# A change to a kernel

A Trainium2 kernel in Tile. Each change is traced through the code before it is run; then its result is given, and at the end why.

## The inputs

From the reference program:

~~~python
D_MODEL = 1024
BATCH = 1
SEQ = 2048
DEPTH = 1
GRID_W = 64
CTX_LEN = 256
SSD_HEAD_DIM = 64
D_SSD = D_MODEL
SSD_HEADS = D_SSD // SSD_HEAD_DIM
D_STATE = 128
D_CONV = 5
CHUNK = 128
D_POOL = D_MODEL
POOL_WINDOWS = (2, 4, 8, 16)
N_POOL_GROUPS = len(POOL_WINDOWS)
POOL_GROUP_DIM = D_POOL // N_POOL_GROUPS
D_MIX = D_SSD + D_POOL
D_XBC = D_SSD + 2 * D_STATE
D_IN_PROJ = D_SSD + D_XBC + 2 * SSD_HEADS + D_POOL
D_FF = ((8 * D_MODEL // 3 + 255) // 256) * 256
DEEPNORM_ALPHA = (2 * DEPTH) ** 0.25
DEEPNORM_BETA = (8 * DEPTH) ** -0.25
LN_EPS = 1e-5
kernel_name = 'hybrid_ssd_pool_deepnorm_dit_block'
_first_inputs = setup_inputs
_narrow_inputs = setup_inputs
~~~

The reference program's inputs, by name, type and shape:

~~~text
x: float32 [1, 2048, 1024]
c: float32 [1, 1024]
ctx: float32 [1, 256, 1024]
c_ctx: float32 [1024]
emb_ln_g: float32 [1024]
emb_ln_b: float32 [1024]
w_ada: float32 [1, 1024, 6144]
b_ada: float32 [1, 6144]
in_proj: float32 [1, 1024, 3360]
conv_w: float32 [1, 5, 1280]
conv_b: float32 [1, 1280]
dt_bias: float32 [1, 2, 16]
a_log: float32 [1, 2, 16]
d_skip: float32 [1, 16]
ssd_norm_g: float32 [1, 1024]
pool_w: float32 [1, 4, 256, 256]
pool_scale: float32 [1, 1024]
w_out: float32 [1, 2048, 1024]
ln1_g: float32 [1, 1024]
ln1_b: float32 [1, 1024]
w_gate: float32 [1, 1024, 2816]
w_up: float32 [1, 1024, 2816]
w_down: float32 [1, 2816, 1024]
ln2_g: float32 [1, 1024]
ln2_b: float32 [1, 1024]
~~~

## The kernel

This version passes the check below. Parts that the changes do not touch are left out, as marked.

~~~python
import math
from contextlib import ExitStack
import concourse.bass as bass
import concourse.tile as tile
from concourse import mybir
from concourse._compat import with_exitstack
F32 = mybir.dt.float32
F32R = mybir.dt.float32r
I32 = mybir.dt.int32
AF = mybir.ActivationFunctionType
ALU = mybir.AluOpType
P = 128
D = 1024
KB = D // P
T = 2048
NCH = T // P
TC = 256
NCC = TC // P
H = 16
HD = 64
DFF = 2816
NFF = DFF // P
EPS = 1e-5
ALPHA = 2.0 ** 0.25
O_X, O_B, O_C, O_DT, O_U = 1024, 2048, 2176, 2304, 2336
WINDOWS = (2, 4, 8, 16)
ROWS, COLS = 32, 64
@with_exitstack
def hybrid_block_kernel(ctx: ExitStack, tc: tile.TileContext, a: dict, out: bass.AP, dbg=None):
    nc = tc.nc
    mult, add, sub, amin = ALU.mult, ALU.add, ALU.subtract, ALU.min
# ... lines 32 to 40 stand in the diff
        return pmm.tile([P, 512], F32, tag="mm", name="mm")
    def ps_tr():
        return ptr.tile([P, 512], F32, tag="tr", name="tr")
    def ps_ss():
        return pss.tile([P, 512], F32, tag="ss", name="ss")
    def load(dst, src):
        nc.sync.dma_start(dst, src)
    def store(dst, src):
        nc.sync.dma_start(dst, src)
    def f32(ap):
        return ap.bitcast(F32)
    def mm(ps, lhsT, rhs, start, stop):
        nc.tensor.matmul(ps, lhsT=lhsT, rhs=rhs, start=start, stop=stop)
    def mm3(ps, lh, ll, rh, rl, nk, first=True, last=True):
        for k in range(nk):
            mm(ps, lh(k), rh(k), first and k == 0, False)
            mm(ps, lh(k), rl(k), False, False)
            mm(ps, ll(k), rh(k), False, last and k == nk - 1)
    def rsqrt(v, n, tag, eng=None):
        eng = eng or nc.vector
        i = small.tile([P, n], I32, tag=tag + "i", name=tag + "i")
        r = small.tile([P, n], F32, tag=tag + "r", name=tag + "r")
# ... lines 63 to 69 stand in the diff
            eng.tensor_tensor(out=r, in0=r, in1=t, op=mult)
        return r
    def ln_stats(x, st, mv):
        nc.vector.bn_stats(out=st[:, 0, :], in_=x[:, 0:512])
        nc.vector.bn_stats(out=st[:, 1, :], in_=x[:, 512:1024])
        nc.vector.bn_aggr(out=mv, in_=st)
    con = cst.tile([P, 6 * P], F32, name="con")
    load(con, a["consts"][:, 0:6 * P])
    ident, m_ui, m_li, m_us, m_ls, m_one = (con[:, i * P:(i + 1) * P] for i in range(6))
    vrow = small.tile([P, P], F32, tag="vrow", name="vrow", bufs=1)
    nc.gpsimd.memset(vrow, 0.0)
    r0 = 0
    for name, n in (("emb_ln_g", 8), ("emb_ln_b", 8), ("ln1_g", 8), ("ln1_b", 8), ("pool_scale", 8),
                    ("ssd_norm_g", 8), ("conv_b", 10), ("conv_w", 50)):
        src = a[name]
# ... lines 85 to 94 left out
    load(hv[:, 32:64], a["a_log"].rearrange("o a b -> (o a b)").partition_broadcast(P))
    load(hv[:, 64:80], a["d_skip"].rearrange("o a -> (o a)").partition_broadcast(P))
    dskip = hv[:, 64:80]
    cvec = small.tile([P, 2, 8], F32, tag="cvec", name="cvec", bufs=1)
    load(cvec[:, 0, :], a["c"].rearrange("o (p k) -> p (o k)", p=P))
    load(cvec[:, 1, :], a["c_ctx"].rearrange("(p k) -> p k", p=P))
    sil = cst.tile([P, 8, 32], F32, name="sil")
    nc.gpsimd.memset(sil, 0.0)
    nc.scalar.activation(out=sil[:, :, 0:2], in_=cvec.rearrange("p r k -> p k r"), func=AF.Silu)
    aneg = cst.tile([P, 32], F32, name="aneg")
    nc.scalar.activation(out=aneg, in_=hv[:, 32:64], func=AF.Exp)
    nc.vector.tensor_scalar(out=aneg, in0=aneg, scalar1=-1.0, scalar2=None, op0=mult)
    xbc_d = dram.tile([T, D + P], F32, name="xbc_d")
# ... lines 108 to 119 stand in the diff
    def ada_rows(g, wpool, kq, bufs):
        brow = wpool.tile([P, 512], F32, tag="brow", name="brow", bufs=1)
        nc.gpsimd.memset(brow, 0.0)
        for q in range(4):
            c0 = g * 2048 + q * 512
            load(brow[32 * q:32 * q + 2, :], b_ada[:, c0:c0 + 512].rearrange("o n -> (o n)").partition_broadcast(2))
        ps = ps_mm()
        for kk in range(0, KB, kq):
            ws = []
            for q in range(4):
                c0 = g * 2048 + q * 512
                w = wpool.tile([P, kq, 512], F32, tag="wada", name="wada", bufs=bufs)
                load(w, w_ada[:, kk:kk + kq, c0:c0 + 512])
                ws.append(w)
            for k in range(kq):
                for q in range(4):
                    mm(ps[32 * q:32 * q + 32, :], sil[:, kk + k, :], ws[q][:, k, :],
                       kk + k == 0, kk + k == KB - 1)
        rows = wpool.tile([P, 512], F32, tag="rows", name="rows", bufs=1)
        nc.vector.tensor_tensor(out=rows, in0=ps, in1=brow, op=add)
        return rows
    def ada_cols(rows, q0, nq, dst):
        pt = ps_tr()
        for b in range(4):
            nc.tensor.transpose(pt[:, b * P:(b + 1) * P], rows[:, b * P:(b + 1) * P], ident)
        view = pt.rearrange("p (b q x) -> p b q x", b=4, q=4)
        for r in range(2):
            nc.vector.tensor_copy(dst[:, r].rearrange("p s (q b) -> p b (s q) ", b=4),
                                  view[:, :, q0:q0 + nq, r])
    mod1 = cst.tile([P, 2, 2, 8], F32, name="mod1")
    modA = cst.tile([P, 2, 8], F32, name="modA")
    modB = cst.tile([P, 2, 8], F32, name="modB")
    stat = cst.tile([P, NCH, 2], F32, name="stat")
    coef_d = dram.tile([P, 5, NCH, 32], F32, name="coef_d")
    hf0 = dram.tile([P, D], F32, name="hf0")
    hb0 = dram.tile([P, D], F32, name="hb0")
    def ln_h(src, nt, t0, r, tp, HT, LT, keep):
        st = small.tile([P, 4, 2, 6], F32, tag="st", name="st")
        mv = small.tile([P, 4, 2], F32, tag="mv", name="mv")
        ve = small.tile([P, 4], F32, tag="ve", name="ve")
        xs = []
        for i in range(nt):
            x = tp.tile([P, D], F32, tag="lnx", name="lnx", bufs=4)
            load(x, src[t0 + i * P:t0 + (i + 1) * P, :])
            ln_stats(x, st[:, i], mv[:, i])
            xs.append(x)
        nc.vector.tensor_scalar(out=ve[:, 0:nt], in0=mv[:, 0:nt, 1], scalar1=EPS, scalar2=None, op0=add)
        rs = rsqrt(ve[:, 0:nt], nt, f"rs{nt}")
        if keep:
            c0 = t0 // P
# ... lines 170 to 185 stand in the diff
        raw = wp.tile([P, KB, P], F32, tag="wraw", name="wraw", bufs=2)
        load(raw, in_proj[:, :, c0:c0 + P])
        wh = wp.tile([P, KB, P], F32R, tag="wh", name="wh", bufs=2)
        wl = wp.tile([P, KB, P], F32R, tag="wl", name="wl", bufs=2)
        nc.scalar.copy(wh, raw)
        nc.gpsimd.tensor_tensor(out=wl, in0=raw, in1=f32(wh), op=sub)
        return wh, wl
    def load_wdt(wp):
        raw = wp.tile([P, KB, 32], F32, tag="dtraw", name="dtraw", bufs=1)
        load(raw, in_proj[:, :, O_DT:O_DT + 32])
        wd = wp.tile([P, KB, P], F32R, tag="wdt", name="wdt", bufs=1)
        nc.vector.memset(f32(wd)[:, :, 64:P], 0.0)
        nc.scalar.copy(wd[:, :, 0:32], raw)
        nc.vector.tensor_tensor(out=wd[:, :, 32:64], in0=raw, in1=f32(wd[:, :, 0:32]), op=sub)
        return wd
    def proj(w, HT, LT, n):
        ps = ps_mm()
        wh, wl = w
        mm3(ps[:, 0:n], lambda k: wh[:, k, :], lambda k: wl[:, k, :], lambda k: HT[:, k, :], lambda k: LT[:, k, :], KB)
        return ps
    def proj_dt(wd, HT, LT, nt, tp, dst):
        n = nt * P
        ps = ps_mm()
# ... lines 209 to 213 left out
        pt = ps_tr()
# ... lines 215 to 222 left out
        bias = hv[:, 0:32].unsqueeze(1).broadcast_to([P, n, 32])
# ... lines 224 to 266 left out
    def heads(ap):
        return ap.rearrange("p (h d) -> p h d", d=HD)
    def bch(ap, n=H, m=HD):
        return ap.unsqueeze(2).broadcast_to([P, n, m])
    def add_state(hn, hp, dec, xw, bt):
        if hp is not None:
            nc.vector.tensor_tensor(out=heads(hn), in0=heads(hp), in1=bch(dec), op=mult)
        for g in range(2):
            ps = ps_ss()
            mm(ps, bt, xw[:, g * 512:(g + 1) * 512], True, True)
            s = slice(g * 512, (g + 1) * 512)
            if hp is not None:
                nc.vector.tensor_tensor(out=hn[:, s], in0=hn[:, s], in1=ps, op=add)
            else:
                nc.vector.tensor_copy(hn[:, s], ps)
# ... lines 282 to 285 left out
    HT = [hpa.tile([P, KB, 512], F32R, name=f"HT{i}") for i in range(2)]
    LT = [hpa.tile([P, KB, 512], F32R, name=f"LT{i}") for i in range(2)]
    sw = ExitStack()
    wp = sw.enter_context(pool("wp", "right"))
    sc = ExitStack()
    cvp = sc.enter_context(pool("cvp", "right"))
    dtv = cvp.tile([P, NCH, 32], F32, name="dtv")
# ... lines 293 to 295 left out
        rows = ada_rows(0, adp, 2, 8)
# ... lines 297 to 309 left out
        wd = load_wdt(cx)
# ... lines 311 to 313 left out
        for blk in (8, 0, 1, 2, 3, 4, 5, 6, 7):
# ... lines 315 to 325 left out
        for dr, order, dst in ((0, (0, 1), hf0), (1, (1, 0), hb0)):
# ... lines 327 to 337 left out
    def conv_main(st, s, ps, blk):
        raw = st.pop("raw", None)
        if raw is None:
            raw = cvp.tile([P, 518], F32, tag="raw", name="raw", bufs=4)
# ... lines 342 to 344 left out
            nxt = cvp.tile([P, 518], F32, tag="raw", name="raw", bufs=4)
# ... lines 346 to 352 left out
        t0 = 512 * s - 2
# ... lines 354 to 358 left out
        pt = ps_tr()
# ... lines 360 to 369 left out
        else:
            nc.scalar.copy(tk, pt.rearrange("p (i x) -> p i x", x=P))
            store(xbc_d[t0:t0 + 512, cols].rearrange("(i p) n -> p i n", p=P), tk)
        if s == 3:
            pe = ps_tr()
            nc.tensor.transpose(pe[0:2, 0:P], cv[:, 512:514], ident)
            te = cvp.tile([2, P], F32, tag="te", name="te", bufs=2)
            nc.scalar.copy(te, pe[0:2, 0:P])
            store(xbc_d[T - 2:T, cols], te)
    wdt = load_wdt(cvp)
    w8, w9 = load_w(wp, O_X + 8 * P), load_w(wp, O_X + 9 * P)
    st8, st9 = {}, {}
    for s in range(4):
        ln_h(x_in, 4, s * 512, 0, lnp, HT[s], LT[s], True)
        proj_dt(wdt, HT[s], LT[s], 4, cvp, dtv[:, 4 * s:4 * s + 4, :])
# ... lines 385 to 398 stand in the diff
            for i, t in enumerate((dtv, acum, eac, wend, cdec)):
                store(coef_d[:, i], t)
            for g in range(4):
                pt = ps_tr()
                nc.tensor.transpose(pt[:, 0:P], acum[:, 4 * g:4 * g + 4, :].rearrange("p c h -> p (c h)"), ident)
# ... lines 404 to 410 stand in the diff
    psct = pl.tile([P, 4 * 96], F32, name="psct")
    load(psct, a["consts"][:, 6 * P:])
    psc = psct.rearrange("p (w x) -> p w x", w=4)
    def pool_block(u, w, ci):
        m = w // 2
        rs, cs = psc[:, ci, 0:32], psc[:, ci, 32:96]
        u3 = u.rearrange("p (r c) -> p r c", c=COLS)
        V = nc.vector
        def buf():
            return pl.tile([P, 3072], F32, tag="T", name="T", bufs=2)
# ... lines 421 to 426 left out
        def tt(o, x, y):
# ... lines 428 to 453 left out
        for lo, hi in ((0, m), (33 - m, 32)):
# ... lines 455 to 461 left out
        while k < w:
            b = buf()
            if 2 * k == w:
                nxt = rowv(b)[:, 0:32]
                tt(nxt, cur[:, :, 8 - m:72 - m], cur[:, :, 8 - m + k:72 - m + k])
            else:
                nxt = colv(b)
                n = 64 + 2 * m - 2 * k
                tt(nxt[:, :, 8 - m:8 - m + n], cur[:, :, 8 - m:8 - m + n], cur[:, :, 8 - m + k:8 - m + k + n])
            cur = nxt
            k *= 2
        for lo, hi in ((0, m), (65 - m, 64)):
            if lo < hi:
# ... lines 475 to 481 stand in the diff
            ps = proj(w, HT[s], LT[s], 512)
            nc.scalar.copy(u[:, s * 512:(s + 1) * 512], ps)
# ... lines 484 to 521 stand in the diff
    nc.vector.scalar_tensor_tensor(out=A2, in0=mod2[:, 0, 1], scalar=1.0, in1=v_l1g, op0=add, op1=mult)
    nc.vector.scalar_tensor_tensor(out=B2, in0=mod2[:, 0, 1], scalar=1.0, in1=v_l1b, op0=add, op1=mult)
    nc.vector.tensor_tensor(out=B2, in0=B2, in1=mod2[:, 0, 0], op=add)
# ... lines 525 to 533 stand in the diff
    with pool("w2p") as w2p:
        g1b = w2p.tile([P, D], F32, name="g1b")
        load(g1b, g_d[0, :].partition_broadcast(P))
        W2H = [w2p.tile([P, D], F32R, name=f"W2H{k}") for k in range(KB)]
        W2L = [w2p.tile([P, D], F32R, name=f"W2L{k}") for k in range(KB)]
        with pool("w2s") as w2s:
            pw = w2s.tile([P, 8, 256], F32, name="pw")
            load(pw, a["pool_w"].rearrange("o g (b p) n -> p (o g b) n", p=P))
            for g in range(4):
# ... lines 543 to 554 left out
                for ob in range(2):
                    pt = ps_tr()
# ... lines 557 to 583 left out
        hb = bp.tile([P, D], F32, tag="hb", name="hb", bufs=2)
        load(hb, hb0)
        for c in range(NCH - 1, -1, -1):
            rows_c = slice(c * P, (c + 1) * P)
            store(hb_d[rows_c, :], hb)
            if c > 0:
                xt = bp.tile([P, D + P], F32, tag="xt", name="xt", bufs=2)
                load(xt, xbc_d[rows_c, :])
                nc.gpsimd.tensor_tensor(out=heads(xt[:, 0:D]), in0=heads(xt[:, 0:D]), in1=bch(wend[:, c, H:2 * H]), op=mult)
                hn = bp.tile([P, D], F32, tag="hb", name="hb", bufs=2)
                add_state(hn, hb, cdec[:, c, H:2 * H], xt[:, 0:D], xt[:, D:D + P])
                hb = hn
            dh, dl = [], []
            for q in range(2):
                d = bp.tile([P, 4, P], F32, tag="d", name="d", bufs=3)
                load(d, dp_d[q * 512:(q + 1) * 512, rows_c].rearrange("(k p) t -> p k t", p=P))
                dh.append(bp.tile([P, 4, P], F32R, tag="dh", name="dh", bufs=3))
                dl.append(bp.tile([P, 4, P], F32R, tag="dl", name="dl", bufs=3))
# ... lines 602 to 608 left out
            for nh in range(2):
                n = slice(nh * 512, (nh + 1) * 512)
                ps = ps_mm()
                mm3(ps, lambda k: dh[k // 4][:, k % 4, :], lambda k: dl[k // 4][:, k % 4, :], lambda k: W2H[k][:, n], lambda k: W2L[k][:, n], KB)
                nc.vector.tensor_tensor(out=x[:, n], in0=x[:, n], in1=ps, op=add)
            store(base_d[rows_c, :], x)
            if c >= NCH - KB:
                k = NCH - 1 - c
                raw = bp.tile([P, D], F32, tag="bx", name="wyraw", bufs=2)
                load(raw, w_out[:, k, :])
                nc.vector.scalar_tensor_tensor(out=raw, in0=raw, scalar=v_ng[:, k:k + 1], in1=g1b, op0=mult, op1=mult)
                nc.scalar.copy(WyH[k], raw)
# ... lines 621 to 711 stand in the diff
            ln_stats(bs, st, mv)
# ... lines 713 to 719 stand in the diff
                    nc.tensor.transpose(pt[:, k * P:(k + 1) * P], bs[:, (4 * g + k) * P:(4 * g + k + 1) * P], ident)
# ... lines 721 to 817 stand in the diff
def _consts():
    import numpy as np
    i = np.arange(P)
    k, m = i[:, None], i[None, :]
    mats = [k == m, k <= m, k >= m, k < m, k > m, np.ones((P, P))]
    c = np.zeros((P, 6 * P + 4 * 96), np.float32)
    for n, t in enumerate(mats):
        c[:, n * P:(n + 1) * P] = t
    for n, w in enumerate(WINDOWS):
# ... lines 827 to 831 left out
def kernel(**inputs):
# ... lines 833 to 836 left out
    arrays, args = {}, {}
    for name in _INS:
        v = np.ascontiguousarray(inputs[name])
        arrays[f"in_{name}"] = v
        args[name] = nc.dram_tensor(f"in_{name}", v.shape, mybir.dt.from_np(v.dtype), kind="ExternalInput").ap()
    arrays["in_consts"] = _consts()
    args["consts"] = nc.dram_tensor("in_consts", arrays["in_consts"].shape, F32, kind="ExternalInput").ap()
# ... lines 844 to 848 left out
~~~

## The check

Each version is built for the chip and then run in the instruction-level simulator with its race detector on. The run must end, and the outputs must be finite and agree with the reference within bounds. A version can fail by a data race, a semaphore race, a deadlock, NaN or inf, wrong values, a read of memory that it has not written, or a refusal by the build. The simulator fills memory that was never written with NaN and refuses most reads of bytes that still belong to an earlier tile. Tile gives a tile its slot at its first write; tiles of one tag take their slots in the order in which the code first writes them, while other ready work may be reordered; a deadlock over slots is found when the kernel is built. The race detector takes semaphore waits and drains, with what follows from them, as order. Queue order serves between TensorE's matmuls and transposes, except in the row-tile case below; on another engine it does not order a compute instruction's write after an earlier compute instruction's read, whatever the distance. It also counts as data races, when nothing orders them, two engines on one PSUM bank and 32-partition quadrant, reads included; two matmuls from different row tiles of one tiling mode into one bank and quadrant; and two Pool instructions in which different Q7 cores both read or both write the same 16 partitions, the cores being counted from each operand's start partition. A wait on an engine's compute instruction covers its earlier compute instructions. Most reads of SBUF or PSUM bytes last written under another tensor's name are refused, padding included.

## Change 1, to the kernel above

~~~diff
--- before.py
+++ after.py
@@ -32,9 +32,10 @@
     dram = ctx.enter_context(tc.tile_pool(name="dram", bufs=1, space=bass.MemoryType.DRAM))
     cst = ctx.enter_context(tc.tile_pool(name="cst", bufs=1))
     small = ctx.enter_context(tc.tile_pool(name="small", bufs=2))
-    pmm = ctx.enter_context(tc.tile_pool(name="pmm", bufs=4, space=bass.MemoryType.PSUM))
-    ptr = ctx.enter_context(tc.tile_pool(name="ptr", bufs=2, space=bass.MemoryType.PSUM))
-    pss = ctx.enter_context(tc.tile_pool(name="pss", bufs=2, space=bass.MemoryType.PSUM))
+    psm = ExitStack()
+    pmm = psm.enter_context(tc.tile_pool(name="pmm", bufs=4, space=bass.MemoryType.PSUM, reuse_waits="tile"))
+    ptr = psm.enter_context(tc.tile_pool(name="ptr", bufs=2, space=bass.MemoryType.PSUM, reuse_waits="tile"))
+    pss = psm.enter_context(tc.tile_pool(name="pss", bufs=2, space=bass.MemoryType.PSUM, reuse_waits="tile"))
     def pool(name, side="left"):
         return tc.tile_pool(name=name, bufs=1, side=side, reuse_waits="tile")
     def ps_mm():
@@ -63,7 +64,7 @@
         t = small.tile([P, n], F32, tag=tag + "t", name=tag + "t")
         nc.vector.tensor_scalar(out=i, in0=v.bitcast(I32), scalar1=1, scalar2=None, op0=ALU.logical_shift_right)
         nc.vector.tensor_scalar(out=r.bitcast(I32), in0=i, scalar1=-1.0, scalar2=float(0x5F3759DF), op0=mult, op1=add)
-        for _ in range(4):
+        for _ in range(3):
             eng.tensor_tensor(out=t, in0=r, in1=r, op=mult)
             eng.tensor_tensor(out=t, in0=t, in1=v, op=mult)
             eng.tensor_scalar(out=t, in0=t, scalar1=-0.5, scalar2=1.5, op0=mult, op1=add)
@@ -108,12 +109,14 @@
     bt_d = dram.tile([P, T], F32, name="bt_d")
     ct_d = dram.tile([P, T], F32, name="ct_d")
     dp_d = dram.tile([D, T], F32, name="dp_d")
-    sz_d = dram.tile([T, D], F32, name="sz_d")
+    sz_d = dram.tile([D, T], F32, name="sz_d")
+    w_d = dram.tile([NCH, P, H * P], F32, name="w_d")
     base_d = dram.tile([T, D], F32, name="base_d")
     hb_d = dram.tile([NCH * P, D], F32, name="hb_d")
     ar_d = dram.tile([NCH, 2, H, P], F32, name="ar_d")
-    ax1_d = dram.tile([T, D], F32, name="ax1_d")
-    h2_d = dram.tile([D, T], F32, name="h2_d")
+    x1_d = dram.tile([T, D], F32, name="x1_d")
+    y_d = dram.tile([2, 7, 512, 512], F32, name="y_d")
+    hid_d = dram.tile([DFF, 2, 2, 512], F32, name="hid_d")
     g_d = dram.tile([2, D], F32, name="g_d")
     w_ada = a["w_ada"].rearrange("o (p k) n -> p (o k) n", p=P)
     b_ada = a["b_ada"]
@@ -170,16 +173,16 @@
             nc.gpsimd.tensor_scalar(out=stat[:, c0:c0 + nt, 0], in0=mv[:, 0:nt, 0], scalar1=1.0, scalar2=0.0, op0=mult, op1=add)
             nc.gpsimd.tensor_scalar(out=stat[:, c0:c0 + nt, 1], in0=rs, scalar1=1.0, scalar2=0.0, op0=mult, op1=add)
         for i in range(nt):
-            nc.vector.tensor_scalar(out=xs[i], in0=xs[i], scalar1=mv[:, i, 0:1], scalar2=rs[:, i:i + 1], op0=sub, op1=mult)
+            nc.gpsimd.tensor_scalar(out=xs[i], in0=xs[i], scalar1=mv[:, i, 0:1], scalar2=rs[:, i:i + 1], op0=sub, op1=mult)
         n = nt * P
         for k in range(KB):
             pt = ps_tr()
             for i in range(nt):
                 nc.tensor.transpose(pt[:, i * P:(i + 1) * P], xs[i][:, k * P:(k + 1) * P], ident)
             h = tp.tile([P, 512], F32, tag="h32", name="h32", bufs=2)
-            nc.vector.tensor_scalar(out=h[:, 0:n], in0=pt[:, 0:n], scalar1=modA[:, r, k:k + 1], scalar2=modB[:, r, k:k + 1], op0=mult, op1=add)
+            nc.scalar.activation(out=h[:, 0:n], in_=pt[:, 0:n], func=AF.Identity, scale=modA[:, r, k:k + 1], bias=modB[:, r, k:k + 1])
             nc.scalar.copy(HT[:, k, :], h[:, 0:n])
-            e = nc.gpsimd if k % 2 else nc.vector
+            e = nc.vector if k % 4 == 3 else nc.gpsimd
             e.tensor_tensor(out=LT[:, k, :], in0=h[:, 0:n], in1=f32(HT[:, k, :]), op=sub)
     in_proj = a["in_proj"].rearrange("o (k p) n -> p (o k) n", p=P)
     def load_w(wp, c0):
@@ -385,14 +388,9 @@
         conv_main(st8, s, proj(w8, HT[s], LT[s], 512), 8)
         conv_main(st9, s, proj(w9, HT[s], LT[s], 512), 9)
     sl.close()
-    sd = ExitStack()
-    dtp = sd.enter_context(pool("dtp", "right"))
-    for blk in range(8):
-        w = load_w(wp, O_X + blk * P)
-        st = {}
-        for s in range(4):
-            conv_main(st, s, proj(w, HT[s], LT[s], 512), blk)
-        if blk == 0:
+    mod2 = cst.tile([P, 2, 2, 8], F32, name="mod2")
+    def dt_stage():
+        with pool("dtp", "right") as dtp:
             acum, eac, wend, cdec = (dtp.tile([P, NCH, 32], F32, name=n) for n in ("acum0", "eac0", "wend0", "cdec0"))
             softplus(dtv, NCH, dtp)
             ssd_coef(dtv, NCH, dtp, acum, eac, wend, cdec)
@@ -404,7 +402,29 @@
                 ar = dtp.tile([P, P], F32, tag="ar", name="ar", bufs=1)
                 nc.scalar.copy(ar, pt[:, 0:P])
                 store(ar_d[4 * g:4 * g + 4].rearrange("c d h i -> (c d h) i"), ar)
-    sd.close()
+    def x_block(blk):
+        w = load_w(wp, O_X + blk * P)
+        st = {}
+        for s in range(4):
+            conv_main(st, s, proj(w, HT[s], LT[s], 512), blk)
+    x_block(0)
+    dt_stage()
+    with pool("zp", "right") as zp:
+        x_block(1)
+        x_block(2)
+        rows = ada_rows(1, zp, 1, 6)
+        for q in range(2):
+            store(g_d[0:1, q * 512:(q + 1) * 512], rows[32 * q:32 * q + 1, :])
+        ada_cols(rows, 2, 2, mod2[:, :, 0:1])
+        x_block(3)
+        x_block(4)
+        rows = ada_rows(2, zp, 1, 6)
+        for q in range(2):
+            store(g_d[1:2, q * 512:(q + 1) * 512], rows[32 * (q + 2):32 * (q + 2) + 1, :])
+        ada_cols(rows, 0, 2, mod2[:, :, 1:2])
+        x_block(5)
+        x_block(6)
+        x_block(7)
     sc.close()
     su = ExitStack()
     pl = su.enter_context(pool("pl", "right"))
@@ -475,7 +495,7 @@
                 nc.gpsimd.tensor_tensor(out=cur[:, :, lo:hi], in0=cur[:, :, lo:hi],
                                         in1=cs[:, lo:hi].unsqueeze(1).broadcast_to([P, ROWS, hi - lo]), op=mult)
         V.scalar_tensor_tensor(out=u3, in0=cur, scalar=1.0 / (w * w), in1=u3, op0=mult, op1=sub)
-    for blk in range(8):
+    for blk in range(7, -1, -1):
         w = load_w(wp, O_U + blk * P)
         u = pl.tile([P, T], F32, tag="u", name="u", bufs=2)
         for s in range(4):
@@ -484,38 +504,47 @@
         pool_block(u, WINDOWS[blk // 2], blk // 2)
         store(dp_d[blk * P:(blk + 1) * P, :], u)
     su.close()
+    def scores(c, kp, acum, dtv):
+        rows_c = slice(c * P, (c + 1) * P)
+        bc = kp.tile([P, 2, P], F32, tag="bc", name="bc", bufs=2)
+        load(bc[:, 0, :], bt_d[:, rows_c])
+        load(bc[:, 1, :], ct_d[:, rows_c])
+        ps = ps_ss()
+        mm(ps[:, 0:P], bc[:, 0, :], bc[:, 1, :], True, True)
+        cb = kp.tile([P, 2, P], F32, tag="cb", name="cb", bufs=2)
+        nc.vector.tensor_tensor(out=cb[:, 0, :], in0=ps[:, 0:P], in1=m_ui, op=mult)
+        nc.vector.tensor_tensor(out=cb[:, 1, :], in0=ps[:, 0:P], in1=m_li, op=mult)
+        for g in range(2):
+            rf = kp.tile([P, 8, P], F32, tag="rf", name="rf", bufs=2)
+            rb = kp.tile([P, 8, P], F32, tag="rb", name="rb", bufs=2)
+            m = kp.tile([P, 8, P], F32, tag="m", name="m", bufs=2)
+            for dr, t in ((0, rf), (1, rb)):
+                load(t.rearrange("p h i -> p (h i)"), ar_d[c, dr, 8 * g:8 * g + 8, :].rearrange("h i -> (h i)").partition_broadcast(P))
+            for hh in range(8):
+                h = 8 * g + hh
+                nc.vector.tensor_scalar(out=rf[:, hh], in0=rf[:, hh], scalar1=acum[:, c, h:h + 1], scalar2=0.0, op0=sub, op1=amin)
+                nc.scalar.activation(out=rb[:, hh], in_=rb[:, hh], func=AF.Relu, bias=acum[:, c, H + h:H + h + 1], scale=-1.0)
+                nc.gpsimd.tensor_scalar(out=m[:, hh], in0=cb[:, 1, :], scalar1=dtv[:, c, H + h:H + h + 1], scalar2=0.0, op0=mult, op1=add)
+            (nc.vector if g else nc.gpsimd).tensor_tensor(out=rf, in0=rf, in1=rb, op=sub)
+            nc.scalar.activation(out=rf, in_=rf, func=AF.Exp)
+            for hh in range(8):
+                h = 8 * g + hh
+                nc.vector.scalar_tensor_tensor(out=m[:, hh], in0=cb[:, 0, :], scalar=dtv[:, c, h:h + 1], in1=m[:, hh], op0=mult, op1=add)
+            nc.vector.tensor_tensor(out=rf, in0=rf, in1=m, op=mult)
+            store(w_d[c, :, g * 1024:(g + 1) * 1024], rf.rearrange("p h i -> p (h i)"))
+    with pool("kp", "right") as kp:
+        cz = kp.tile([P, 2, NCH, 32], F32, name="cz")
+        load(cz, coef_d[:, 0:2])
+        for blk in range(8):
+            w = load_w(wp, blk * P)
+            for s in range(4):
+                ps = proj(w, HT[s], LT[s], 512)
+                sz = kp.tile([P, 512], F32, tag="sz", name="sz", bufs=2)
+                nc.scalar.activation(out=sz, in_=ps, func=AF.Silu)
+                store(sz_d[blk * P:(blk + 1) * P, s * 512:(s + 1) * 512], sz)
+            scores(2 * blk, kp, cz[:, 1], cz[:, 0])
+            scores(2 * blk + 1, kp, cz[:, 1], cz[:, 0])
     sw.close()
-    with pool("zp", "right") as zp:
-        mod2 = cst.tile([P, 2, 2, 8], F32, name="mod2")
-        rows = ada_rows(1, zp, 1, 6)
-        for q in range(2):
-            store(g_d[0:1, q * 512:(q + 1) * 512], rows[32 * q:32 * q + 1, :])
-        ada_cols(rows, 2, 2, mod2[:, :, 0:1])
-        rows = ada_rows(2, zp, 1, 6)
-        for q in range(2):
-            store(g_d[1:2, q * 512:(q + 1) * 512], rows[32 * (q + 2):32 * (q + 2) + 1, :])
-        ada_cols(rows, 0, 2, mod2[:, :, 1:2])
-    ph2z = ExitStack()
-    zp = ph2z.enter_context(pool("zw", "right"))
-    for nh in range(2):
-        wz = []
-        for k in range(KB):
-            raw = zp.tile([P, 512], F32, tag="zraw", name="zraw", bufs=2)
-            load(raw, in_proj[:, k, nh * 512:(nh + 1) * 512])
-            wh = zp.tile([P, 512], F32R, tag="zh", name="zh", bufs=9)
-            wl = zp.tile([P, 512], F32R, tag="zl", name="zl", bufs=9)
-            nc.scalar.copy(wh, raw)
-            nc.gpsimd.tensor_tensor(out=wl, in0=raw, in1=f32(wh), op=sub)
-            wz.append((wh, wl))
-        for c in range(NCH):
-            s, o = c // 4, (c % 4) * P
-            ps = ps_mm()
-            mm3(ps, lambda k: HT[s][:, k, o:o + P], lambda k: LT[s][:, k, o:o + P],
-                lambda k: wz[k][0], lambda k: wz[k][1], KB)
-            sz = zp.tile([P, 512], F32, tag="sz", name="sz", bufs=3)
-            nc.scalar.activation(out=sz, in_=ps, func=AF.Silu)
-            store(sz_d[c * P:(c + 1) * P, nh * 512:(nh + 1) * 512], sz)
-    ph2z.close()
     ph2.close()
     A2 = cst.tile([P, 8], F32, name="A2")
     B2 = cst.tile([P, 8], F32, name="B2")
@@ -525,9 +554,9 @@
     w_out = a["w_out"].rearrange("o (k p) n -> p (o k) n", p=P)
     ph3 = ExitStack()
     cfp = ph3.enter_context(pool("cfp"))
-    coef = cfp.tile([P, 5, NCH, 32], F32, name="coef")
-    load(coef, coef_d)
-    dtv, acum, eac, wend, cdec = (coef[:, i] for i in range(5))
+    coef = cfp.tile([P, 3, NCH, 32], F32, name="coef")
+    load(coef, coef_d[:, 2:5])
+    eac, wend, cdec = (coef[:, i] for i in range(3))
     wyp = ph3.enter_context(pool("wyp"))
     WyH = [wyp.tile([P, D], F32R, name=f"WyH{k}") for k in range(KB)]
     WyL = [wyp.tile([P, D], F32R, name=f"WyL{k}") for k in range(KB)]
@@ -621,91 +650,74 @@
                 nc.vector.tensor_tensor(out=WyL[k], in0=raw, in1=f32(WyH[k]), op=sub)
         sb.close()
     with pool("sp") as sp:
-        l1g = sp.tile([P, D], F32, name="l1g")
-        l1b = sp.tile([P, D], F32, name="l1b")
-        load(l1g, a["ln1_g"].rearrange("o n -> (o n)").partition_broadcast(P))
-        load(l1b, a["ln1_b"].rearrange("o n -> (o n)").partition_broadcast(P))
-        nc.gpsimd.tensor_scalar(out=l1g, in0=l1g, scalar1=ALPHA, scalar2=0.0, op0=mult, op1=add)
-        nc.gpsimd.tensor_scalar(out=l1b, in0=l1b, scalar1=ALPHA, scalar2=0.0, op0=mult, op1=add)
         hf = sp.tile([P, D], F32, tag="hf", name="hf", bufs=2)
         load(hf, hf0)
-        for c in range(NCH):
+        h2e = None
+        def scan_in(c, hf):
             rows_c = slice(c * P, (c + 1) * P)
             xt = sp.tile([P, D + P], F32, tag="xt", name="xt", bufs=2)
             load(xt, xbc_d[rows_c, :])
-            bc = sp.tile([P, 2, P], F32, tag="bc", name="bc", bufs=2)
-            load(bc[:, 0, :], bt_d[:, rows_c])
-            load(bc[:, 1, :], ct_d[:, rows_c])
+            ctk = sp.tile([P, P], F32, tag="ctk", name="ctk", bufs=2)
+            load(ctk, ct_d[:, rows_c])
             hb = sp.tile([P, D], F32, tag="hbp", name="hbp", bufs=2)
             load(hb, hb_d[rows_c, :])
-            sz = sp.tile([P, D], F32, tag="sz", name="sz", bufs=2)
-            load(sz, sz_d[rows_c, :])
-            bs = sp.tile([P, D], F32, tag="bs", name="bs", bufs=2)
-            load(bs, base_d[rows_c, :])
-            ps = ps_ss()
-            mm(ps[:, 0:P], bc[:, 0, :], bc[:, 1, :], True, True)
-            cb = sp.tile([P, 2, P], F32, tag="cb", name="cb", bufs=2)
-            nc.vector.tensor_tensor(out=cb[:, 0, :], in0=ps[:, 0:P], in1=m_ui, op=mult)
-            nc.vector.tensor_tensor(out=cb[:, 1, :], in0=ps[:, 0:P], in1=m_li, op=mult)
-            dx = sp.tile([P, D], F32, tag="dx", name="dx", bufs=1)
-            nc.gpsimd.tensor_tensor(out=heads(dx), in0=heads(xt[:, 0:D]), in1=bch(dskip), op=mult)
-            y = sp.tile([P, D], F32, tag="y", name="y", bufs=1)
+            wt = sp.tile([P, H, P], F32, tag="wt", name="wt", bufs=2)
+            load(wt.rearrange("p h i -> p (h i)"), w_d[c])
+            sz = sp.tile([P, KB, P], F32, tag="sz", name="sz", bufs=2)
+            load(sz, sz_d[:, rows_c].rearrange("(k p) t -> p k t", p=P))
+            t = sp.tile([P, D], F32, tag="t", name="t", bufs=2)
+            nc.gpsimd.tensor_tensor(out=heads(t), in0=heads(xt[:, 0:D]), in1=bch(dskip), op=mult)
             for g in range(2):
                 n = slice(g * 512, (g + 1) * 512)
-                rf = sp.tile([P, 8, P], F32, tag="rf", name="rf", bufs=2)
-                rb = sp.tile([P, 8, P], F32, tag="rb", name="rb", bufs=2)
-                m = sp.tile([P, 8, P], F32, tag="m", name="m", bufs=1)
-                load(rf, ar_d[c, 0, 8 * g:8 * g + 8, :].rearrange("h i -> (h i)").partition_broadcast(P).rearrange("p (h i) -> p h i", i=P))
-                load(rb, ar_d[c, 1, 8 * g:8 * g + 8, :].rearrange("h i -> (h i)").partition_broadcast(P).rearrange("p (h i) -> p h i", i=P))
-                for hh in range(8):
-                    h = 8 * g + hh
-                    nc.vector.tensor_scalar(out=rf[:, hh], in0=rf[:, hh], scalar1=acum[:, c, h:h + 1], scalar2=0.0, op0=sub, op1=amin)
-                    nc.scalar.activation(out=rb[:, hh], in_=rb[:, hh], func=AF.Relu, bias=acum[:, c, H + h:H + h + 1], scale=-1.0)
-                    nc.gpsimd.tensor_scalar(out=m[:, hh], in0=cb[:, 1, :], scalar1=dtv[:, c, H + h:H + h + 1], scalar2=0.0, op0=mult, op1=add)
-                nc.vector.tensor_tensor(out=rf, in0=rf, in1=rb, op=sub)
-                nc.scalar.activation(out=rf, in_=rf, func=AF.Exp)
-                for hh in range(8):
-                    h = 8 * g + hh
-                    nc.vector.scalar_tensor_tensor(out=m[:, hh], in0=cb[:, 0, :], scalar=dtv[:, c, h:h + 1], in1=m[:, hh], op0=mult, op1=add)
-                nc.vector.tensor_tensor(out=rf, in0=rf, in1=m, op=mult)
                 pf, pb = ps_ss(), ps_ss()
-                mm(pf, bc[:, 1, :], hf[:, n], True, True)
-                t1 = sp.tile([P, 512], F32, tag="t1", name="t1", bufs=1)
+                mm(pf, ctk, hf[:, n], True, True)
+                mm(pb, ctk, hb[:, n], True, True)
+                t1 = sp.tile([P, 512], F32, tag="t1", name="t1", bufs=2)
                 nc.vector.tensor_tensor(out=heads(t1), in0=heads(pf), in1=bch(eac[:, c, 8 * g:8 * g + 8], 8), op=mult)
-                mm(pb, bc[:, 1, :], hb[:, n], True, True)
                 t2 = sp.tile([P, 512], F32, tag="t2", name="t2", bufs=1)
                 nc.vector.tensor_tensor(out=heads(t2), in0=heads(pb), in1=bch(eac[:, c, H + 8 * g:H + 8 * g + 8], 8), op=mult)
                 nc.gpsimd.tensor_tensor(out=t1, in0=t1, in1=t2, op=add)
-                nc.gpsimd.tensor_tensor(out=t1, in0=t1, in1=dx[:, n], op=add)
-                pd = ps_ss()
-                for hh in range(8):
-                    mm(pd[:, hh * HD:(hh + 1) * HD], rf[:, hh], xt[:, (8 * g + hh) * HD:(8 * g + hh + 1) * HD], True, True)
-                nc.vector.tensor_tensor(out=y[:, n], in0=t1, in1=pd, op=add)
-                nc.vector.tensor_tensor(out=y[:, n], in0=y[:, n], in1=sz[:, n], op=mult)
+                nc.gpsimd.tensor_tensor(out=t[:, n], in0=t[:, n], in1=t1, op=add)
+            hn = None
             if c < NCH - 1:
-                nc.gpsimd.tensor_tensor(out=heads(xt[:, 0:D]), in0=heads(xt[:, 0:D]), in1=bch(wend[:, c, 0:H]), op=mult)
+                xw = sp.tile([P, D], F32, tag="xw", name="xw", bufs=1)
+                nc.gpsimd.tensor_tensor(out=heads(xw), in0=heads(xt[:, 0:D]), in1=bch(wend[:, c, 0:H]), op=mult)
                 hn = sp.tile([P, D], F32, tag="hf", name="hf", bufs=2)
-                add_state(hn, hf, cdec[:, c, 0:H], xt[:, 0:D], xt[:, D:D + P])
-                hf = hn
-            ss = small.tile([P, 2], F32, tag="ssq", name="ssq")
-            nc.scalar.activation(out=dx, in_=y, func=AF.Square, accum_out=ss[:, 0:1])
-            nc.vector.tensor_scalar(out=ss[:, 1:2], in0=ss[:, 0:1], scalar1=1.0 / D, scalar2=EPS, op0=mult, op1=add)
-            r = rsqrt(ss[:, 1:2], 1, "ry")
-            nc.vector.tensor_scalar(out=y, in0=y, scalar1=r, scalar2=None, op0=mult)
+                add_state(hn, hf, cdec[:, c, 0:H], xw, xt[:, D:D + P])
+            return hn, (xt, wt, sz, t)
+        def scan_y(xt, wt, sz, t):
             yh = sp.tile([P, KB, P], F32R, tag="yh", name="yh", bufs=2)
             yl = sp.tile([P, KB, P], F32R, tag="yl", name="yl", bufs=2)
+            y = sp.tile([P, KB, P], F32, tag="y", name="y", bufs=1)
             for g in range(2):
-                pt = ps_tr()
-                for k in range(4):
-                    nc.tensor.transpose(pt[:, k * P:(k + 1) * P], y[:, (4 * g + k) * P:(4 * g + k + 1) * P], ident)
-                o = yh[:, 4 * g:4 * g + 4, :].rearrange("p k t -> p (k t)")
-                nc.scalar.copy(o, pt)
-                nc.vector.tensor_tensor(out=yl[:, 4 * g:4 * g + 4, :].rearrange("p k t -> p (k t)"), in0=pt, in1=f32(o), op=sub)
+                ps = ps_tr()
+                for q in range(4):
+                    pr = 4 * g + q
+                    o = slice(q * P, (q + 1) * P)
+                    mm(ps[:, o], t[:, pr * P:(pr + 1) * P], ident, True, False)
+                    for e in range(2):
+                        mm(ps[64 * e:64 * e + 64, o], xt[:, pr * P + 64 * e:pr * P + 64 * e + 64], wt[:, 2 * pr + e], False, True)
+                k = slice(4 * g, 4 * g + 4)
+                nc.vector.tensor_tensor(out=y[:, k, :], in0=ps.rearrange("p (k t) -> p k t", t=P), in1=sz[:, k, :], op=mult)
+                nc.scalar.copy(yh[:, k, :], y[:, k, :])
+                nc.gpsimd.tensor_tensor(out=yl[:, k, :], in0=y[:, k, :], in1=f32(yh[:, k, :]), op=sub)
+                nc.scalar.activation(out=y[:, k, :], in_=y[:, k, :], func=AF.Square)
+            sq = sp.tile([P, P], F32, tag="sq", name="sq", bufs=1)
+            nc.vector.tensor_reduce(out=sq, in_=y.rearrange("p k t -> p t k"), axis=mybir.AxisListType.X, op=add)
+            ps = ps_ss()
+            mm(ps[:, 0:2], sq, m_one[:, 0:2], True, True)
+            ve = small.tile([P, 1], F32, tag="ssq", name="ssq")
+            nc.vector.tensor_scalar(out=ve, in0=ps[:, 0:1], scalar1=1.0 / D, scalar2=EPS, op0=mult, op1=add)
+            return yh, yl, rsqrt(ve, 1, "ry")
+        def out_proj(c, yh, yl, r):
+            rows_c = slice(c * P, (c + 1) * P)
+            bs = sp.tile([P, D], F32, tag="bs", name="bs", bufs=3)
+            load(bs, base_d[rows_c, :])
             for nh in range(2):
                 n = slice(nh * 512, (nh + 1) * 512)
                 ps = ps_mm()
                 mm3(ps, lambda k: yh[:, k, :], lambda k: yl[:, k, :], lambda k: WyH[k][:, n], lambda k: WyL[k][:, n], KB)
-                nc.vector.tensor_tensor(out=bs[:, n], in0=bs[:, n], in1=ps, op=add)
+                nc.vector.scalar_tensor_tensor(out=bs[:, n], in0=ps, scalar=r, in1=bs[:, n], op0=mult, op1=add)
             st = small.tile([P, 2, 6], F32, tag="st1", name="st1")
             mv = small.tile([P, 2], F32, tag="mv1", name="mv1")
             ve = small.tile([P, 1], F32, tag="ve1", name="ve1")
@@ -713,7 +725,11 @@
             nc.vector.tensor_scalar(out=ve, in0=mv[:, 1:2], scalar1=EPS, scalar2=None, op0=add)
             r = rsqrt(ve, 1, "r1")
             nc.vector.tensor_scalar(out=bs, in0=bs, scalar1=mv[:, 0:1], scalar2=r, op0=sub, op1=mult)
-            h2 = sp.tile([P, KB, P], F32, tag="h2", name="h2", bufs=1)
+            store(x1_d[rows_c, :], bs)
+            return bs
+        def to_ffn(c, bs):
+            nonlocal h2e
+            h2 = sp.tile([P, KB, P], F32, tag="h2", name="h2", bufs=2)
             for g in range(2):
                 pt = ps_tr()
                 for k in range(4):
@@ -721,97 +737,179 @@
                 for k in range(4):
                     kk = 4 * g + k
                     nc.scalar.activation(out=h2[:, kk, :], in_=pt[:, k * P:(k + 1) * P], func=AF.Identity, bias=B2[:, kk:kk + 1], scale=A2[:, kk:kk + 1])
-            store(h2_d[:, rows_c].rearrange("(k p) t -> p k t", p=P), h2)
-            ax = sp.tile([P, D], F32, tag="ax", name="ax", bufs=1)
-            nc.gpsimd.tensor_tensor(out=ax, in0=bs, in1=l1g, op=mult)
-            nc.gpsimd.tensor_tensor(out=ax, in0=ax, in1=l1b, op=add)
-            store(ax1_d[rows_c, :], ax)
+            half, o = c // 8, slice((c % 8) // 2 * P, (c % 8) // 2 * P + P)
+            def put(op, src):
+                store(y_d[half, op, :, o].rearrange("(k p) t -> p k t", p=P), src)
+            if c % 2 == 0:
+                h2e = h2
+                put(0, h2[:, 0:4])
+                put(1, h2[:, 4:8])
+                return
+            y11, y21, y12, y22 = h2e[:, 0:4], h2e[:, 4:8], h2[:, 0:4], h2[:, 4:8]
+            put(2, y22)
+            tt = [sp.tile([P, 4, P], F32, tag=f"T{i}", name=f"T{i}", bufs=1) for i in range(4)]
+            for i, (x, y) in enumerate(((y12, y11), (y22, tt[0]), (y22, y12), (y21, tt[1]))):
+                nc.vector.tensor_tensor(out=tt[i], in0=x, in1=y, op=sub)
+                put(3 + i, tt[i])
+        pend_o = pend_f = None
+        for c in range(NCH):
+            hf, args = scan_in(c, hf)
+            if pend_f:
+                to_ffn(*pend_f)
+            ys = scan_y(*args)
+            pend_f = None
+            if pend_o:
+                cc = pend_o[0]
+                pend_f = (cc, out_proj(*pend_o))
+            pend_o = (c,) + ys
+        cc = pend_o[0]
+        to_ffn(*pend_f)
+        to_ffn(cc, out_proj(*pend_o))
     ph3.close()
+    psm.close()
+    ps8 = ctx.enter_context(tc.tile_pool(name="ps8", bufs=8, space=bass.MemoryType.PSUM, reuse_waits="tile"))
+    def ps_8():
+        return ps8.tile([P, 512], F32, tag="b", name="b")
     w_gate = a["w_gate"].rearrange("o (k p) n -> p (o k) n", p=P)
     w_up = a["w_up"].rearrange("o (k p) n -> p (o k) n", p=P)
     w_down = a["w_down"].rearrange("o (k p) n -> p (o k) n", p=P)
-    with pool("ff") as fp, pool("fw") as fw:
-        g2b = fp.tile([P, D], F32, name="g2b")
-        l2g = fp.tile([P, D], F32, name="l2g")
-        l2b = fp.tile([P, D], F32, name="l2b")
+    with pool("yp") as yp, pool("fw") as fw:
+        def y_operand(half, op):
+            yh = yp.tile([P, 4, 512], F32R, tag=f"yh{op}", name=f"yh{op}")
+            yl = yp.tile([P, 4, 512], F32R, tag=f"yl{op}", name=f"yl{op}")
+            for k in range(4):
+                raw = fw.tile([P, 512], F32, tag="yraw", name="yraw", bufs=2)
+                load(raw, y_d[half, op, k * P:(k + 1) * P, :])
+                nc.scalar.copy(yh[:, k, :], raw)
+                nc.vector.tensor_tensor(out=yl[:, k, :], in0=raw, in1=f32(yh[:, k, :]), op=sub)
+            return yh, yl
+        def x_split(src, i):
+            h = fw.tile([P, 4, P], F32R, tag="xh", name="xh", bufs=11)
+            l = fw.tile([P, 4, P], F32R, tag="xl", name="xl", bufs=11)
+            nc.scalar.copy(h, src)
+            (nc.vector if i % 3 == 0 else nc.gpsimd).tensor_tensor(out=l, in0=src, in1=f32(h), op=sub)
+            return h, l
+        def product(x, y):
+            ps = ps_8()
+            mm3(ps, lambda k: x[0][:, k, :], lambda k: x[1][:, k, :], lambda k: y[0][:, k, :], lambda k: y[1][:, k, :], 4)
+            return ps
+        def ev():
+            return fw.tile([P, 512], F32, tag="ev", name="ev", bufs=9)
+        def plus(t, ps, o=None):
+            o = t if o is None else o
+            nc.vector.tensor_tensor(out=o, in0=t, in1=ps, op=add)
+            return o
+        def blocks(wsrc, j, Y, use):
+            raw = fw.tile([P, KB, 2 * P], F32, tag="wraw", name="wraw", bufs=2)
+            load(raw, wsrc[:, :, j * P:(j + 2) * P])
+            x11, x12, x21, x22 = raw[:, 0:4, 0:P], raw[:, 4:8, 0:P], raw[:, 0:4, P:2 * P], raw[:, 4:8, P:2 * P]
+            def comb(x, y, op, eng):
+                t = fw.tile([P, 4, P], F32, tag="xs", name="xs", bufs=2)
+                eng.tensor_tensor(out=t, in0=x, in1=y, op=op)
+                return t
+            X11 = x_split(x11, 0)
+            p = product(X11, Y(0))
+            u = ev()
+            nc.scalar.copy(u, p)
+            X12 = x_split(x12, 1)
+            p = product(X12, Y(1))
+            use(0, 0, plus(u, p, ev()))
+            s1 = comb(x21, x22, add, nc.vector)
+            s2 = comb(s1, x11, sub, nc.vector)
+            S1 = x_split(s1, 4)
+            S2 = x_split(s2, 2)
+            p = product(S2, Y(4))
+            plus(u, p)
+            s3 = comb(x11, x21, sub, nc.gpsimd)
+            S3 = x_split(s3, 3)
+            p = product(S3, Y(5))
+            u3 = plus(u, p, ev())
+            p = product(S1, Y(3))
+            use(1, 1, plus(u3, p, ev()))
+            plus(u, p)
+            s4 = comb(x12, s2, sub, nc.gpsimd)
+            S4 = x_split(s4, 5)
+            p = product(S4, Y(2))
+            use(0, 1, plus(u, p))
+            X22 = x_split(x22, 6)
+            p = product(X22, Y(6))
+            use(1, 0, plus(u3, p))
+        for half in range(2):
+            ops = {}
+            def Y(op):
+                if op not in ops:
+                    ops[op] = y_operand(half, op)
+                return ops[op]
+            for j in range(0, NFF, 2):
+                sg = {}
+                def use_gate(i, k, v):
+                    nc.scalar.activation(out=v, in_=v, func=AF.Silu)
+                    sg[i, k] = v
+                def use_up(i, k, v):
+                    t = sg[i, k]
+                    nc.vector.tensor_tensor(out=t, in0=t, in1=v, op=mult)
+                    store(hid_d[(j + i) * P:(j + i + 1) * P, half, k, :], t)
+                blocks(w_gate, j, Y, use_gate)
+                blocks(w_up, j, Y, use_up)
+    with pool("dp") as dp:
+        g2b = dp.tile([P, D], F32, name="g2b")
         load(g2b, g_d[1, :].partition_broadcast(P))
-        load(l2g, a["ln2_g"].rearrange("o n -> (o n)").partition_broadcast(P))
-        load(l2b, a["ln2_b"].rearrange("o n -> (o n)").partition_broadcast(P))
-        for half in range(2):
-            h2H, h2L, acc = [], [], []
-            for tb in range(2):
-                hh = fp.tile([P, KB, 512], F32R, tag=f"h2H{tb}", name=f"h2H{tb}")
-                hl = fp.tile([P, KB, 512], F32R, tag=f"h2L{tb}", name=f"h2L{tb}")
-                t0 = half * 1024 + tb * 512
-                for k in range(KB):
-                    raw = fw.tile([P, 512], F32, tag="h2raw", name="h2raw", bufs=3)
-                    load(raw, h2_d[k * P:(k + 1) * P, t0:t0 + 512])
-                    nc.scalar.copy(hh[:, k, :], raw)
-                    nc.vector.tensor_tensor(out=hl[:, k, :], in0=raw, in1=f32(hh[:, k, :]), op=sub)
-                h2H.append(hh)
-                h2L.append(hl)
-            for t in range(8):
-                ac = fp.tile([P, D], F32, tag=f"acc{t}", name=f"acc{t}")
-                load(ac, ax1_d[half * 1024 + t * P:half * 1024 + (t + 1) * P, :])
-                acc.append(ac)
-            def w_split(src, tag, scaled):
-                raw = fw.tile([P, D], F32, tag="fraw", name="fraw", bufs=3)
-                load(raw.rearrange("p (k n) -> p k n", n=src.shape[-1]) if len(src.shape) == 3 else raw, src)
-                if scaled:
-                    nc.gpsimd.tensor_tensor(out=raw, in0=raw, in1=g2b, op=mult)
-                wh = fw.tile([P, D], F32R, tag=tag + "h", name=tag + "h", bufs=2)
-                wl = fw.tile([P, D], F32R, tag=tag + "l", name=tag + "l", bufs=2)
+        bvec = {}
+        for n in ("ln1_g", "ln1_b", "ln2_g", "ln2_b"):
+            bvec[n] = dp.tile([P, D], F32, name=n + "_t")
+            load(bvec[n], a[n].rearrange("o n -> (o n)").partition_broadcast(P))
+        for n in ("ln1_g", "ln1_b"):
+            nc.gpsimd.tensor_scalar(out=bvec[n], in0=bvec[n], scalar1=ALPHA, scalar2=0.0, op0=mult, op1=add)
+        GR = ((0, 6), (6, 12), (12, 17), (17, 22))
+        y0 = [dp.tile([P, 512], F32, name=f"y0_{c}") for c in range(NCH)]
+        for nh in range(2):
+            n = slice(nh * 512, (nh + 1) * 512)
+            wd = []
+            for k in range(NFF):
+                raw = dp.tile([P, 512], F32, tag="draw", name="draw", bufs=3)
+                load(raw, w_down[:, k, n])
+                nc.gpsimd.tensor_tensor(out=raw, in0=raw, in1=g2b[:, n], op=mult)
+                wh = dp.tile([P, 512], F32R, tag="wdh", name="wdh", bufs=NFF)
+                wl = dp.tile([P, 512], F32R, tag="wdl", name="wdl", bufs=NFF)
                 nc.scalar.copy(wh, raw)
-                nc.gpsimd.tensor_tensor(out=wl, in0=raw, in1=f32(wh), op=sub)
-                return wh, wl
-            def down(j, hid, wd):
-                for t in range(8):
-                    hh, hl = hid[t // 4]
-                    o = slice((t % 4) * P, (t % 4 + 1) * P)
-                    for nh in range(2):
-                        n = slice(nh * 512, (nh + 1) * 512)
-                        ps = ps_mm()
-                        mm3(ps, lambda k: hh[:, o], lambda k: hl[:, o], lambda k: wd[0][:, n], lambda k: wd[1][:, n], 1)
-                        nc.vector.tensor_tensor(out=acc[t][:, n], in0=acc[t][:, n], in1=ps, op=add)
-                    if j == NFF - 1:
-                        final(t)
-            def final(t):
-                x = acc[t]
+                nc.vector.tensor_tensor(out=wl, in0=raw, in1=f32(wh), op=sub)
+                wd.append((wh, wl))
+            for c in range(NCH):
+                half, par, slot = c // 8, c % 2, (c % 8) // 2
+                hh, hl = {}, {}
+                for lo, hi in GR:
+                    raw = dp.tile([P, 6, P], F32, tag="hraw", name="hraw", bufs=3)[:, 0:hi - lo]
+                    load(raw, hid_d[lo * P:hi * P, half, par, slot * P:(slot + 1) * P].rearrange("(k p) t -> p k t", p=P))
+                    th = dp.tile([P, 6, P], F32R, tag="hh", name="hh", bufs=6)[:, 0:hi - lo]
+                    tl = dp.tile([P, 6, P], F32R, tag="hl", name="hl", bufs=6)[:, 0:hi - lo]
+                    nc.scalar.copy(th, raw)
+                    nc.vector.tensor_tensor(out=tl, in0=raw, in1=f32(th), op=sub)
+                    for k in range(lo, hi):
+                        hh[k], hl[k] = th[:, k - lo, :], tl[:, k - lo, :]
+                x1 = dp.tile([P, 512], F32, tag="x1", name="x1", bufs=2)
+                load(x1, x1_d[c * P:(c + 1) * P, n])
+                nc.gpsimd.tensor_tensor(out=x1, in0=x1, in1=bvec["ln1_g"][:, n], op=mult)
+                nc.gpsimd.tensor_tensor(out=x1, in0=x1, in1=bvec["ln1_b"][:, n], op=add)
+                ps = ps_8()
+                mm3(ps, lambda k: hh[k], lambda k: hl[k], lambda k: wd[k][0], lambda k: wd[k][1], NFF)
+                if nh == 0:
+                    nc.vector.tensor_tensor(out=y0[c], in0=x1, in1=ps, op=add)
+                    continue
+                nc.vector.tensor_tensor(out=x1, in0=x1, in1=ps, op=add)
                 st = small.tile([P, 2, 6], F32, tag="st2", name="st2")
                 mv = small.tile([P, 2], F32, tag="mv2", name="mv2")
                 ve = small.tile([P, 1], F32, tag="ve2", name="ve2")
-                ln_stats(x, st, mv)
+                nc.vector.bn_stats(out=st[:, 0, :], in_=y0[c])
+                nc.vector.bn_stats(out=st[:, 1, :], in_=x1)
+                nc.vector.bn_aggr(out=mv, in_=st)
                 nc.vector.tensor_scalar(out=ve, in0=mv[:, 1:2], scalar1=EPS, scalar2=None, op0=add)
                 r = rsqrt(ve, 1, "r2")
-                nc.vector.tensor_scalar(out=x, in0=x, scalar1=mv[:, 0:1], scalar2=r, op0=sub, op1=mult)
-                nc.gpsimd.tensor_tensor(out=x, in0=x, in1=l2g, op=mult)
-                nc.gpsimd.tensor_tensor(out=x, in0=x, in1=l2b, op=add)
-                t0 = half * 1024 + t * P
-                store(out[t0:t0 + P, :], x)
-            pend = None
-            for j in range(NFF):
-                fc = slice(j * P, (j + 1) * P)
-                wg = w_split(w_gate[:, :, fc], "wg", False)
-                wu = w_split(w_up[:, :, fc], "wu", False)
-                wd = w_split(w_down[:, j, :], "wd", True)
-                hid = []
-                for tb in range(2):
-                    pg, pu = ps_ss(), ps_ss()
-                    for ps, w in ((pg, wg), (pu, wu)):
-                        mm3(ps, lambda k: w[0][:, k * P:(k + 1) * P], lambda k: w[1][:, k * P:(k + 1) * P],
-                            lambda k: h2H[tb][:, k, :], lambda k: h2L[tb][:, k, :], KB)
-                    sg = fw.tile([P, 512], F32, tag="sg", name="sg", bufs=2)
-                    nc.scalar.activation(out=sg, in_=pg, func=AF.Silu)
-                    nc.vector.tensor_tensor(out=sg, in0=sg, in1=pu, op=mult)
-                    hh = fw.tile([P, 512], F32R, tag="hh", name="hh", bufs=4)
-                    hl = fw.tile([P, 512], F32R, tag="hl", name="hl", bufs=4)
-                    nc.scalar.copy(hh, sg)
-                    nc.vector.tensor_tensor(out=hl, in0=sg, in1=f32(hh), op=sub)
-                    hid.append((hh, hl))
-                if pend:
-                    down(*pend)
-                pend = (j, hid, wd)
-            down(*pend)
+                for i, x, e in ((0, y0[c], nc.gpsimd), (1, x1, nc.vector)):
+                    m = slice(i * 512, (i + 1) * 512)
+                    nc.vector.tensor_scalar(out=x, in0=x, scalar1=mv[:, 0:1], scalar2=r, op0=sub, op1=mult)
+                    e.tensor_tensor(out=x, in0=x, in1=bvec["ln2_g"][:, m], op=mult)
+                    e.tensor_tensor(out=x, in0=x, in1=bvec["ln2_b"][:, m], op=add)
+                    store(out[c * P:(c + 1) * P, m], x)
 _INS = ['x', 'c', 'ctx', 'c_ctx', 'emb_ln_g', 'emb_ln_b', 'w_ada', 'b_ada', 'in_proj', 'conv_w', 'conv_b',
         'dt_bias', 'a_log', 'd_skip', 'ssd_norm_g', 'pool_w', 'pool_scale', 'w_out', 'ln1_g', 'ln1_b',
         'w_gate', 'w_up', 'w_down', 'ln2_g', 'ln2_b']
~~~

### Trace

1. Hunks in order.
   - PSUM pools pmm/ptr/pss (4+2+2 banks) move into `psm` with `reuse_waits="tile"`.
   - rsqrt loses one iteration.
   - DRAM: `sz_d` becomes [D,T]; new `w_d`, `x1_d`, `y_d`, `hid_d`.
   - ln_h changes engines.
   - The dt stage becomes a function; ada groups 1 and 2 move between x blocks.
   - Pool blocks run in reverse.
   - New `scores` plus a transposed z projection in `kp`.
   - coef shrinks to 3 planes.
   - The scan splits into scan_in, scan_y, out_proj and to_ffn.
   - psm closes and ps8 (8 banks) opens.
   - The FFN uses seven products per 2x2 block; the down projection is separate.

2. rsqrt: can three steps suffice? The seed is off by about 3.4%; Newton gives about 1.7e-3, 5e-6, then 1e-10 or below fp32 rounding. Harmless.

3. ln_h: is every operand legal? GpSimd takes `xs[i]`, `mv`, `rs`, and `h`, `HT`, all SBUF. The PSUM read of `pt` sits on ScalarE, with [P,1] scale and bias. No Pool instruction touches PSUM.

4. dt stage: `acum, eac, wend, cdec` are now local. Who reads them later? `cz` loads `coef_d[:, 0:2]`, so cz[:,0]=dtv and cz[:,1]=acum, and the call passes `cz[:, 1], cz[:, 0]` into `(acum, dtv)`. `coef_d[:, 2:5]` gives eac, wend, cdec, in the stored order `(dtv, acum, eac, wend, cdec)`. The indices agree.

5. zp nests inside cvp and wp on the right and closes before `sc.close()`. zp holds wada 6×2 KiB, brow 2, rows 2 = 16 KiB; HT/LT 128, wp 24. Part of cvp is left out, so that total cannot be formed. kp holds cz 4, bc 2, cb 2, rf/rb/m 24, sz 4 = 36 KiB, beside 152 KiB: 188 plus constants, below 208.

6. z: `proj(w, ...)` with the weight as stationary gives [channel, token], stored at `sz_d[blk*P.., s*512..]`. scan_in reads `sz_d[:, rows_c]` as p k t, matching. In scores, rf[j,h,i] is the old product, stored to `w_d[c,:,g*1024..]`; both halves are written before `load(..., w_d[c])`.

7. scan_y accumulation: does `start=True` for q=1 destroy q=0? The Trainium skill (PSUM page) says first_mm clears bits over the bank and written quadrants, not data. q=0 runs start, e=0, e=1 before q=1 starts, so its sum is complete. For pr=0, `t[:,0:128].T @ ident` writes all four quadrants in columns 0..127 and sets the bits; e=0 adds into partitions 0..63, e=1 into 64..127. K is 128 for all, so only column tiles differ and queue order serves. xt slice [P,64] against wt [P,128] gives [64,128]: x transposed times w, the transpose of the old `pd`. Last pair pr=7: xt columns 896..1023, heads 14 and 15. Good.

8. RMS: y is squared in place on ScalarE after GpSimd reads y for yl; this is a write after a read on another engine, which Tile tracks. The reduce sums k, and `mm(ps[:, 0:2], sq, m_one[:, 0:2])` sums partitions to token rows. r scales after the projection, which is linear. The gain v_ng sits in WyH.

9. Pipeline lifetimes. c=0: pend_o=(0). c=1: scan_y(1), out_proj(0), pend_f=0. c=2: scan_in(2), to_ffn(0), scan_y(2), out_proj(1). yh, yl and "ryr" need two live tiles, with two slots. c=15: to_ffn(13), scan_y(15), out_proj(14); the tail does to_ffn(14), out_proj(15), to_ffn(15). bs has 3 slots and at most 2 are live. h2e and h2 fit in two slots; the next even chunk writes after the odd one's differences. hf alternates over two. xw replaces the in-place scaling, since scan_y still needs xt. scan_in's pf, pb fill two ss banks, and add_state waits for their readers, which come earlier.

10. Winograd: T1=y12-y11, T2=y22-T1, T3=y22-y12, and T4 is y21-T2, sign reversed. P1+P2 goes to (0,0). u=P1+P6, u3=u+P7; (1,1)=u3+P5; u+P5+P3 goes to (0,1); u3 plus A22·(y21-T2) to (1,0). S1..S4 match: s1=x21+x22, s2=s1-x11, s3=x11-x21, s4=x12-s2. Indices i (feature) and k (chunk parity) match `hid_d[..., half, k, :]`, and the down phase reads half=c//8, par=c%2, slot=(c%8)//2: for c=13, half 1, par 1, slot 2, the same slot to_ffn used.

11. Tag "xs", bufs=2: can s4 get a slot? s3 needs s1 gone: its readers are comb s2 and the S1 split, both earlier. s4 reads s2, so s2 is held; s3's reader is `x_split(s3, 3)`, earlier, so s3's slot becomes free. Slots come from a free pool, so s4 takes s3's. A strict rotation would hand it s2's and lock; Tile's description speaks of a free pool.

12. "ev", bufs=9: gate keeps 4 tiles, up adds u, C11, u3, C22, for 8; each sg dies at its own use. "xh" needs few at once of 11. PSUM products are consumed by the following adds, over 8 banks. y_operand of half 1 waits for half 0's last product, already written.

13. Space in the FFN: yp 7×2×8192=114688. fw: yraw 4096, xh+xl 45056, ev 18432, wraw 16384, xs 4096 = 88064. Sum 202752. Printed cst: con 3072, sil 1024, aneg, mod1, stat and mod2 128 each, modA, modB, A2 and B2 192 in all = 4800. small is about 2.6 KB. That gives about 210.2 KB against about 212,800 bytes, leaving under 3 KB for hv and the vector columns, about 832 bytes if each is held once. It fits, closely.

14. dp: g2b 4, bvec 16, y0 32, draw 6, wdh/wdl 88, hraw 9, hh/hl 36, x1 4 = 195 KiB. sp: coef 6, Wy 64, rest about 117, so 187. GR sums to 22 blocks. y0[c] is written at nh=0 before bn_stats at nh=1. x1·ALPHA·g + ALPHA·b reproduces the old ax1.

15. psm closes after ph3, so all eight banks are handed to ps8; Tile makes the new tiles wait for old accessors.

16. Forecast: no fault is found. The riskiest accesses are the 64-partition accumulations onto the identity product, closed by the per-quadrant has_written rule, and s4's slot, closed by the earlier S3 split. The tight FFN space and the unseen lines leave some doubt. A pass is expected.

Verdict before the run: it passes the check (chance of passing: 77 in 100).

### Result

The version passed the check.

## Why change 1 passed

A near version deadlocked:

~~~text
DeadlockException: Deadlock detected!
Tile xs_12187 (needed by I-12188, InstTensorTensor from kernel.py::808) is waiting for a slot of tag 'xs' (without tag= or offset=, a tile's tag is its name) of pool 'fw' (bufs=2); all of that tag's slots are held by xs_12147, xs_12149.
Tile wraw_12490 (needed by I-12491, InstDMACopy from kernel.py::48) is waiting for a slot of tag 'wraw' (without tag= or offset=, a tile's tag is its name) of pool 'fw' (bufs=2); all of that tag's slots are held by wraw_12070, wraw_12341.
[cut]
~~~

From that version to this one:

~~~diff
--- before.py
+++ after.py
@@ -817,4 +817,5 @@
             s1 = comb(x21, x22, add, nc.vector)
             s2 = comb(s1, x11, sub, nc.vector)
+            S1 = x_split(s1, 4)
             S2 = x_split(s2, 2)
             p = product(S2, Y(4))
@@ -824,5 +825,4 @@
             p = product(S3, Y(5))
             u3 = plus(u, p, ev())
-            S1 = x_split(s1, 4)
             p = product(S1, Y(3))
             use(1, 1, plus(u3, p, ev()))
~~~

The tightest place is tag "xs" in `blocks`, with `bufs=2`. `s1` and `s2` fill both slots, and `s2` must stay until `s4 = comb(x12, s2, sub, nc.gpsimd)`. So `s3` can only take `s1`'s slot. The last reader of `s1` is `S1 = x_split(s1, 4)`, which now stands before `s3`'s write and needs nothing later, so the slot comes free. `s4` then takes `s3`'s slot after `S3 = x_split(s3, 3)`.

In the near version that split stood after `u3 = plus(u, p, ev())`. Its message has xs_12187, needed by an InstTensorTensor, waiting while xs_12147 and xs_12149 hold both slots: likely `s3` waiting on `s1` and `s2`. The moved line cannot run ahead, since tiles of tag "xh" are first written in code order and `S3`'s comes before `S1`'s. `S3` needs `s3`, which closes the cycle. The wraw line is likely a later weight load stuck behind it.

The deciding rule, first writes of one tag in code order, is the stated behaviour of Tile; the message confirms the full slots. A build deadlock gives no program for a chip.

The trace in hindsight. The forecast was right. Step 11 decided it: it found that `s1`'s readers, "comb s2 and the S1 split, both earlier", free the slot for `s3`, and that `s4` can take `s3`'s. It did not name the first-write order of "xh", which is what would stop a later split from running early. The result settles the doubt in step 11 about rotation against a free pool, as the build finds slots for `s4`, and the fit left open in steps 5 and 13, which rested on left-out tiles of cvp and on the left-out lines around hv and the vector columns.

To carry over. When temporaries share a tag with few slots, check that every reader of the tile whose slot is needed stands in the code before the next first write, and that this reader's own output tag does not queue it behind a tile that depends on that write.
